# A change to a kernel

A Trainium2 kernel in Tile. Each change is traced through the code before it is run; then its result is given, and at the end why.

## The inputs

From the reference program:

~~~python
D_MODEL = 1024
BATCH = 1
SEQ = 512
DEPTH = 2
CHUNK = 64
N_MIXERS = 2
N_MAMBA = (DEPTH + 1) // 2
N_RWKV = DEPTH // 2
N_VRES = max(N_RWKV - 1, 0)
D_FF = 2816
FFN_HALF = 0.5
NORM_EPS = 1e-6
N_NORMS = 6
M_EXPAND = 2
M_D_INNER = M_EXPAND * D_MODEL
M_HEADDIM = 64
M_HEADS = M_D_INNER // M_HEADDIM
M_GROUPS = 8
M_HPG = M_HEADS // M_GROUPS
M_D_STATE = 128
M_D_CONV = 4
M_CONV_DIM = M_D_INNER + 2 * M_GROUPS * M_D_STATE
M_D_IN_PROJ = M_D_INNER + M_CONV_DIM + M_HEADS
M_DT_MIN = 0.001
M_DT_MAX = 0.1
M_NORM_EPS = 1e-5
R_HEAD = 64
R_HEADS = D_MODEL // R_HEAD
R_DECAY_LORA = 64
R_AAA_LORA = 64
R_MV_LORA = 32
R_GATE_LORA = 128
R_N_SHIFT = 6
R_LNX_EPS = 64e-5
R_L2_EPS = 1e-12
kernel_name = "hybrid_mamba2_rwkv7_macaron_sandwich"
_first_inputs = setup_inputs
_narrow_inputs = setup_inputs
~~~

The reference program's inputs, by name, type and shape:

~~~text
x: float32 [1, 512, 1024]
norms: float32 [2, 6, 1024]
ffn_w_in: float32 [2, 2, 1024, 5632]
ffn_w_out: float32 [2, 2, 2816, 1024]
m_in_proj: float32 [1, 1024, 6176]
m_conv_w: float32 [1, 4, 4096]
m_conv_b: float32 [1, 4096]
m_dt_bias: float32 [1, 32]
m_A_log: float32 [1, 32]
m_D: float32 [1, 32]
m_norm_w: float32 [1, 2048]
m_out_proj: float32 [1, 2048, 1024]
r_mix: float32 [1, 6, 1024]
r_w_rkv: float32 [1, 3, 1024, 1024]
r_w_o: float32 [1, 1024, 1024]
r_w0: float32 [1, 1024]
r_w1: float32 [1, 1024, 64]
r_w2: float32 [1, 64, 1024]
r_a0: float32 [1, 1024]
r_a1: float32 [1, 1024, 64]
r_a2: float32 [1, 64, 1024]
r_v0: float32 [0, 1024]
r_v1: float32 [0, 1024, 32]
r_v2: float32 [0, 32, 1024]
r_g1: float32 [1, 1024, 128]
r_g2: float32 [1, 128, 1024]
r_k_k: float32 [1, 1024]
r_k_a: float32 [1, 1024]
r_r_k: float32 [1, 16, 64]
r_lnx_w: float32 [1, 1024]
r_lnx_b: float32 [1, 1024]
~~~

## The kernel

This version passes the check below. Parts that the changes do not touch are left out, as marked.

~~~python
from contextlib import ExitStack
import numpy as np
import concourse.bass as bass
import concourse.bacc as bacc
import concourse.tile as tile
from concourse import mybir
from concourse.bass_utils import run_bass_kernel_spmd
F32 = mybir.dt.float32
F32R = mybir.dt.float32r
I32 = mybir.dt.int32
AF = mybir.ActivationFunctionType
ALU = mybir.AluOpType
PSUM = bass.MemoryType.PSUM
DRAM = bass.MemoryType.DRAM
P = 128
T = 512
HT = 256
HALF = (slice(0, 256), slice(256, 512))
SLAB = 1024
D = 1024
KD = D // P
DFF = 2816
KF = DFF // P
EPS = 1e-6
MG = 8
MH = 32
MEPS = 1e-5
# ... lines 28 to 33 left out
V_AL = V_DT + 1
V_MIX = V_AL + 32
V_W0 = V_MIX + 48
V_A0 = V_W0 + 8
V_KK = V_A0 + 8
V_KA = V_KK + 8
V_RK = V_KA + 8
V_LW = V_RK + 8
V_LB = V_LW + 8
V_END = V_LB + 8
# ... lines 44 to 47 left out
NP = 8
DECAY = float(np.exp(-0.5))
REPS = 64e-5
class Stream:
    def __init__(self, nc, raw, split, aps, ahead=6, split_ahead=4):
        self.nc, self.raw, self.split, self.aps = nc, raw, split, aps
        self.loaded, self.parts = [], []
        self.pos = 0
        self.ahead, self.split_ahead = ahead, split_ahead
# ... lines 57 to 69 left out
            hi = self.split.tile([P, SLAB], F32R, tag="whi", name=f"whi{i}")
            lo = self.split.tile([P, SLAB], F32R, tag="wlo", name=f"wlo{i}")
# ... lines 72 to 74 left out
    def pause_after(self, n):
        self.limit = self.pos + n
    def resume(self):
        self.limit = len(self.aps)
        self._load(self.pos + 3)
    def get(self):
        i = self.pos
        self.pos += 1
        self._load(i + self.ahead)
# ... lines 84 to 89 stand in the diff
        raise NotImplementedError
    def pre_x(self, hf, k):
        t, sl = self.t, HALF[hf]
        if hf == 0:
            if k == 0:
                self.x = []
                self.rs = t.slot("rs")
            self.x.append((t.slot("xh", F32R), t.slot("xl", F32R)))
# ... lines 98 to 107 left out
class Trunk:
    def __init__(self, ctx, tc, ins, out, plan=("ffn0", "mamba", "ffn1", "ffn2", "rwkv", "ffn3")):
        nc = self.nc = tc.nc
        self.tc, self.ins = tc, ins
        self.const = ctx.enter_context(tc.tile_pool(name="const", bufs=1))
        self.small = ctx.enter_context(tc.tile_pool(name="small", bufs=4))
        self.ps = ctx.enter_context(tc.tile_pool(name="ps", bufs=8, space=PSUM))
        self.dram = ctx.enter_context(tc.tile_pool(name="dram", bufs=1, space=DRAM))
        raw = ctx.enter_context(tc.tile_pool(name="raw", bufs=4))
        split = ctx.enter_context(tc.tile_pool(name="split", bufs=8))
# ... lines 118 to 121 left out
        self.stream = Stream(nc, raw, split, [ap for s in stages for ap in s.slabs()])
        self.h = [self.slot("h") for _ in range(KD)]
        x = ins["x"].rearrange("p (k t) -> p k t", k=KD)
        self.vec = self.const.tile([P, V_END], F32, tag="vec", name="vec")
        self.cst = self.const.tile([P, C_END], F32, tag="cst", name="cst")
        nc.scalar.dma_start(self.vec, ins["vec"])
        for hf in range(2):
# ... lines 129 to 131 left out
        self.ident = self.cst[:, C_ID:C_ID + P]
# ... lines 133 to 135 left out
        for hf in range(2):
# ... lines 137 to 140 left out
        for i, st in enumerate(stages):
            st.body(stages[i + 1] if i + 1 < len(stages) else Output(self, out))
    def slot(self, name, dtype=F32):
        return self.slots.tile([P, T], dtype, tag="s", name=name)
    def bank(self, name):
        return self.ps.tile([P, T], F32, tag="ps", name=name)
    def mm(self, out, lhsT, rhs, start, stop=True):
        self.nc.tensor.matmul(out, lhsT, rhs, start=start, stop=stop, skip_group_check=True)
    def mm3(self, out, w, x, start, stop):
        self.mm(out, w[0], x[0], start, False)
        self.mm(out, w[0], x[1], False, False)
        self.mm(out, w[1], x[0], False, stop)
    def parts(self, t):
        hh, hl = self.slot("hh", F32R), self.slot("hl", F32R)
        self.nc.scalar.copy(hh, t)
        self.nc.vector.tensor_tensor(out=hl, in0=t, in1=hh.bitcast(F32), op=ALU.subtract)
        return hh, hl
    def tt(self, out, a, b, op, eng=None):
        (eng or self.nc.vector).tensor_tensor(out=out, in0=a, in1=b, op=op)
    def stt(self, out, a, s, b, op0, op1):
        self.nc.vector.scalar_tensor_tensor(out=out, in0=a, scalar=s, in1=b, op0=op0, op1=op1)
    def rsqrt(self, y, x):
        nc = self.nc
        p, n = x.shape
        t = self.small.tile([P, 64], F32, tag="rs_t", name="rs_t")[:p, :n]
        g = self.small.tile([P, 64], F32, tag="rs_g", name="rs_g")[:p, :n]
        nc.vector.tensor_scalar(out=t.bitcast(I32), in0=x.bitcast(I32), scalar1=1, scalar2=None,
                                op0=ALU.logical_shift_right)
        nc.vector.tensor_scalar(out=g.bitcast(I32), in0=t.bitcast(I32), scalar1=-1.0, scalar2=float(0x5F3759DF),
                                op0=ALU.mult, op1=ALU.add)
        for it in range(3):
            self.tt(t, g, g, ALU.mult)
            self.stt(t, t, -0.5, x, ALU.mult, ALU.mult)
            self.stt(y if it == 2 else g, t, 1.5, g, ALU.add, ALU.mult)
    def rows(self, acc, rb, ssq, nb, mean, eps):
        for b in range(nb):
            for j, s in enumerate(ssq):
                self.mm(acc[:, b:b + 1], s[:, b * P:(b + 1) * P], self.ones[:, 0:1],
                        start=(b == 0 and j == 0), stop=(j == len(ssq) - 1))
        ms = self.small.tile([P, 32], F32, tag="ms", name="ms")[:, :nb]
        self.nc.vector.tensor_scalar(out=ms, in0=acc[:, :nb], scalar1=mean, scalar2=eps, op0=ALU.mult, op1=ALU.add)
        r = self.small.tile([P, 32], F32, tag="rr", name="rr")[:, :nb]
        self.rsqrt(r, ms)
        for b in range(nb):
            self.mm(rb[:, b * P:(b + 1) * P], r[:, b:b + 1].broadcast_to([P, P]), self.ident, start=(b == 0))
# ... lines 186 to 203 stand in the diff
        tg = [self.slot("tg") for _ in range(4)]
        sq = self.slot("sq")
        for mp in range(4):
            a = acc[mp]
            if mp == 0:
                nc.scalar.square(sq, a)
            else:
                s2 = self.slot("sq2")
                nc.scalar.square(s2, a)
                self.tt(sq, sq, s2, ALU.add, nc.vector if mp == 3 else nc.gpsimd)
            for j in range(2):
                k = 2 * mp + j
                nc.vector.tensor_scalar(out=tg[mp][:, j * HT:(j + 1) * HT], in0=a[:, j * HT:(j + 1) * HT],
                                        scalar1=self.vec[:, gi * 8 + k: gi * 8 + k + 1], scalar2=None, op0=ALU.mult)
        if hf == 0:
            self.new_rs()
        b = self.rs_bank
        rb = self.rows(b[:, :8], b[:, HT:], [sq[:, :HT], sq[:, HT:]], 2, 1.0 / D / scale ** 2, EPS / scale ** 2)
        for k in range(KD):
            t = tg[k // 2][:, (k % 2) * HT:(k % 2 + 1) * HT]
# ... lines 224 to 230 stand in the diff
            ms = slice(m * P, (m + 1) * P)
            self.mm3(o, [a[:, ms] for a in w], [a[:, HALF[hf]] for a in x], k == 0 and m % 2 == 0, k == nk - 1)
        for k in range(nk - tail):
            w = self.stream.get()
            x = get(k)
            for m in range(KD):
                for hf in range(2):
                    mm(hf, m, k, w, x)
# ... lines 239 to 247 stand in the diff
            nxt.pre_rs(hf)
    def proj(self, outs, x, t0, n, m=P, step=P, first=True):
        for k in range(KD):
            for o, w, c in outs:
                self.mm3(o, [a[:, c + k * step: c + k * step + m] for a in w], [a[:, t0:t0 + n] for a in x[k]],
                         first and k == 0, k == KD - 1)
# ... lines 254 to 261 left out
class Ffn(Stage):
    HEAD = 2
# ... lines 264 to 266 left out
    def head(self, hf):
# ... lines 268 to 271 left out
        banks = [t.bank("head") for _ in range(self.HEAD)]
# ... lines 273 to 290 left out
        for hf in range(2):
# ... lines 292 to 301 left out
class Mamba(Stage):
    def slabs(self):
        ins = self.t.ins
# ... lines 305 to 321 left out
        sm = lambda nm: t.small.tile([P, P], F32, tag="sp_" + nm, name=nm, bufs=1)[:, :n]
        e, s, q, p = sm("e"), sm("s"), sm("q"), sm("p")
        t.stt(e, x, -1.0, x, ALU.mult, ALU.max)
        nc.scalar.activation(e, e, AF.Exp, scale=-1.0)
# ... lines 326 to 335 left out
    def body(self, nxt):
        t, nc = self.t, self.nc
        vec, rs = t.vec, self.rs
        sm = lambda nm: t.small.tile([P, P], F32, tag="m_" + nm, name=nm, bufs=1)
# ... lines 340 to 348 left out
        pt = t.bank("dtT")
# ... lines 350 to 364 left out
        pr = t.bank("acumr")
        for c in range(4):
            t.mm(pr[:MH, c * P:(c + 1) * P], da[:, c * MH:(c + 1) * MH], t.tri, c == 0)
        ar = t.slot("ar")
# ... lines 369 to 382 left out
        def project(g):
            res = []
            for s in range(3):
                if g == 0 and s == 0:
                    raws = raw0
                else:
                    raws = []
                    for i in range(2):
                        o = t.bank("pj")
                        t.proj([(o, t.stream.get(), 0)], self.x, 0, T)
                        r = t.slot("raw")
                        t.tt(r, o, rs, ALU.mult)
                        raws.append(r)
                        if i == 0:
                            yield None
                for i, r in enumerate(raws):
                    if s == 0:
                        res.append(conv(r, 16 + 8 * i + g))
                    elif s == 1:
                        res.append(conv(r, 2 * g + i))
                    else:
                        nc.scalar.activation(r, r, AF.Silu)
                        res.append(r)
                yield None
            yield res
        def ssd(g, Bf, Cf, x0, x1, z0, z1):
# ... lines 409 to 469 left out
            for q, (xf, zf) in enumerate(((x0, z0), (x1, z1))):
# ... lines 471 to 486 left out
                s2 = t.slot("sq")
# ... lines 488 to 493 left out
            rb = t.rows(t.bank("g_acc"), t.bank("g_rb"), [sqs[0]], 4, 1.0 / 256, MEPS)
# ... lines 495 to 500 left out
        for g in range(MG + 1):
# ... lines 502 to 506 left out
            if prev is not None:
                for _ in prev:
                    pass
            prev = ssd(g, *cur) if cur is not None else None
        def get(k):
            y = t.slot("yn")
            nc.sync.dma_start(y, yn_d[k])
# ... lines 514 to 570 stand in the diff
        td = t.dram.tile([P, 2, 32, 32], F32, tag="rtd", name="rtd")
# ... lines 572 to 632 stand in the diff
        for tag in ("whi", "wlo"):
            z = t.stream.split.tile([P, SLAB], F32, tag=tag, name="abd")
            nc.gpsimd.memset(z, 0.0)
            abd.append(z)
        def lora2(rows, i):
            o = t.bank("lora2")
# ... lines 639 to 692 stand in the diff
            for c2 in range(2):
                for bb in range(2):
                    for j in range(2):
                        dst = am[2 * bb + j][c2 * 64:c2 * 64 + 64, :].rearrange("p (s t) -> p s t", s=16)
                        nc.sync.dma_start(dst, gsrc[c2, bb][:, j * 16:(j + 1) * 16, bb * 32:bb * 32 + 32])
            tm = [t.stream.raw.tile([P, 32, 32], F32, tag="raw", name="tm") for _ in range(2)]
# ... lines 699 to 705 left out
            for s in range(1, 31):
                n = 31 - s
                for b in range(2):
# ... lines 709 to 712 left out
                    t.tt(tm[b][:, 0:s, s + 1:], tm[b][:, 0:s, s + 1:], t3, ALU.add)
                yield
            for b in range(2):
                nc.sync.dma_start(td[:, b], tm[b])
            rt = [t.slot("rt") for _ in range(2)]
            for j in range(2):
                nc.vector.tensor_copy(rt[j].rearrange("p (t s) -> p t s", t=16),
# ... lines 720 to 755 stand in the diff
            z2 = [t.stream.raw.tile([P, SLAB], F32, tag="raw", name="arb") for _ in range(2)]
            for z in z2:
                nc.gpsimd.memset(z, 0.0)
            arb.append([z2[j // 2][:, (j % 2) * T:(j % 2 + 1) * T] for j in range(4)])
            tz.append([t.slot("tz") for _ in range(2)])
            for z in tz[-1]:
                nc.gpsimd.memset(z, 0.0)
        sb = [t.slot("S") for _ in range(2)]
        for z in sb:
            nc.gpsimd.memset(z, 0.0)
        ys = [t.slot("y") for _ in range(NP)]
# ... lines 767 to 786 stand in the diff
                for bb in range(2):
                    dst = tzz[c2][ha * 64 + bb * 32:ha * 64 + bb * 32 + 32].rearrange("p (j t) -> p j t", j=8)
                    nc.sync.dma_start(dst[:, :, bb * 32:bb * 32 + 32],
# ... lines 790 to 810 stand in the diff
                for c2 in range(2):
                    t.mm(pv[c2 * 64:c2 * 64 + 64, il * P:(il + 1) * P], ls(vs[4 * gq + il], 2 * cq + c2), cmat, il == 0)
            for c2 in range(2):
                hv, ha = slice(c2 * 64, c2 * 64 + 64), slice(64 - c2 * 64, P - c2 * 64)
# ... lines 815 to 857 stand in the diff
                rv = rk[:, il * P:(il + 1) * P]
# ... lines 859 to 955 stand in the diff
    a["x"] = f("x")[0].T.reshape(KD, P, T).transpose(1, 0, 2).reshape(P, KD * T)
    a["win"] = f("ffn_w_in").reshape(4, KD, P, 2, KF, P).transpose(0, 4, 3, 2, 1, 5).reshape(4, 2 * KF, P, KD * P)
    a["wout"] = f("ffn_w_out").reshape(4, KF, P, D)
    w = f("m_in_proj")[0]
    a["mdt"] = w[:, 6144:].reshape(KD, P, MH).transpose(1, 0, 2).reshape(P, KD * MH)
    tiles = w[:, :6144].reshape(KD, P, 48, P).transpose(2, 1, 0, 3)
# ... lines 962 to 980 left out
    sl = lambda v: v.reshape(KD, P, -1).transpose(1, 0, 2).reshape(P, -1)
# ... lines 982 to 999 left out
        np.eye(P, dtype=np.float32), np.ones((P, P), np.float32), np.triu(np.ones((P, P), np.float32)),
# ... lines 1001 to 1005 left out
    ins = {k: nc.dram_tensor(f"in_{k}_dram", v.shape, mybir.dt.from_np(v.dtype), kind="ExternalInput").ap()
           for k, v in arrays.items()}
# ... lines 1008 to 1013 left out
~~~

## The check

Each version is built for the chip and then run in the instruction-level simulator with its race detector on. The run must end, and the outputs must be finite and agree with the reference within bounds. A version can fail by a data race, a semaphore race, a deadlock, NaN or inf, wrong values, a read of memory that it has not written, or a refusal by the build. The simulator fills memory that was never written with NaN and refuses most reads of bytes that still belong to an earlier tile. Tile gives a tile its slot at its first write; tiles of one tag take their slots in the order in which the code first writes them, while other ready work may be reordered; a deadlock over slots is found when the kernel is built.

## Change 1, to the kernel above

~~~diff
--- before.py
+++ after.py
@@ -84,6 +84,7 @@
         self._split(i + self.split_ahead)
         return self.parts[i]
 class Stage:
+    TAIL = 4
     def __init__(self, t, gi, scale):
         self.t, self.nc, self.gi, self.scale = t, t.nc, gi, scale
     def slabs(self):
@@ -186,18 +187,18 @@
         return rb
     def new_rs(self):
         self.rs_bank = self.bank("rs_bank")
-    def h_rstd(self, sl):
+    def h_rstd(self, sl, fast=False):
         nc = self.nc
-        sq = self.slot("sq")
+        sqs = []
         for k in range(KD):
-            if k == 0:
-                nc.scalar.square(sq[:, :HT], self.h[0][:, sl])
+            s2 = self.slot("sq")[:, :HT]
+            nc.scalar.square(s2, self.h[k][:, sl])
+            if k % 2 if fast and k < 6 else k and not fast:
+                self.tt(sqs[-1], sqs[-1], s2, ALU.add, nc.gpsimd)
             else:
-                s2 = self.slot("sq2")
-                nc.scalar.square(s2[:, :HT], self.h[k][:, sl])
-                self.tt(sq[:, :HT], sq[:, :HT], s2[:, :HT], ALU.add, nc.gpsimd)
+                sqs.append(s2)
         b = self.rs_bank
-        return self.rows(b[:, :8], b[:, HT:], [sq], 2, 1.0 / D, EPS)
+        return self.rows(b[:, :8], b[:, HT:], sqs, 2, 1.0 / D, EPS)
     def post_norm(self, hf, acc, gi, scale, nxt):
         nc = self.nc
         sl = HALF[hf]
@@ -224,7 +225,8 @@
             self.tt(t, t, rb, ALU.mult)
             self.tt(self.h[k][:, sl], self.h[k][:, sl], t, ALU.add, nc.vector if k == 0 else nc.gpsimd)
             nxt.pre_x(hf, k)
-    def out_phase(self, get, nk, gi, scale, nxt, tail=4):
+    def out_phase(self, get, nk, gi, scale, nxt, tail=0):
+        tail = tail or nxt.TAIL
         acc = [[self.bank(f"acc{hf}{mp}") for mp in range(4)] for hf in range(2)]
         def mm(hf, m, k, w, x):
             o = acc[hf][m // 2][:, (m % 2) * HT:(m % 2 + 1) * HT]
@@ -239,9 +241,9 @@
         ws = [self.stream.get() for _ in range(tail)]
         xs = [get(k) for k in range(nk - tail, nk)]
         for hf in range(2):
-            for m in range(KD):
-                for i in range(tail):
-                    mm(hf, m, nk - tail + i, ws[i], xs[i])
+            steps = [(m, i) for m in range(KD) for i in range(tail)]
+            for m, i in sorted(steps, key=lambda s: s[1]) if tail == nk and hf == 0 else steps:
+                mm(hf, m, nk - tail + i, ws[i], xs[i])
             self.post_norm(hf, acc[hf], gi, scale, nxt)
         for hf in range(2):
             nxt.head(hf)
@@ -514,57 +516,61 @@
             return t.parts(y)
         t.out_phase(get, 2 * MG, self.gi + 1, self.scale, nxt)
 class Rwkv(Stage):
+    HEAD = 4
+    TAIL = 6
     def slabs(self):
         ins = self.t.ins
         k, r, v = ([ins["rkrv"][8 * m + j] for j in range(8)] for m in range(3))
         (w1, a1, g1), (w2a2, g2) = ([ins[n][j] for j in range(c)] for n, c in (("rl1", 3), ("rl2", 2)))
-        return k[:4] + [w1] + k[4:6] + [a1] + k[6:] + [w2a2] + r + v + [g1, g2] + [ins["rwo"][j] for j in range(8)]
+        return k[:6] + [w1] + k[6:] + [a1, w2a2] + r + v[:2] + [g1] + v[2:] + [g2] + [ins["rwo"][j] for j in range(8)]
     def pre_x(self, hf, k):
         pass
     def pre_rs(self, hf):
         pass
     def mix1(self, i, k, sl, hh, hl):
-        t = self.t
-        m = t.slot("xm")[:, sl]
-        t.stt(m, self.dl[k][:, sl], t.vec[:, V_MIX + i * 8 + k: V_MIX + i * 8 + k + 1], self.u[k][:, sl],
-              ALU.mult, ALU.add)
-        self.nc.scalar.copy(hh[:, sl], m)
-        t.tt(hl[:, sl], m, hh[:, sl].bitcast(F32), ALU.subtract, self.nc.vector if k % 3 == 0 else self.nc.gpsimd)
-    def mixed(self, i):
+        t, u = self.t, self.u[k]
+        c = i * 8 + k
+        a, b = max(sl.start, 1), sl.stop
+        m = t.slot("xm")
+        self.nc.scalar.mul(m[:, sl], u[:, sl], self.om[:, c:c + 1])
+        t.stt(m[:, a:b], u[:, a - 1:b - 1], t.vec[:, V_MIX + c:V_MIX + c + 1], m[:, a:b], ALU.mult, ALU.add)
+        self.nc.scalar.copy(hh[:, sl], m[:, sl])
+        t.tt(hl[:, sl], m[:, sl], hh[:, sl].bitcast(F32), ALU.subtract, self.nc.gpsimd if k % 2 else self.nc.vector)
+    def pair(self):
+        return self.t.slot("xmh", F32R), self.t.slot("xml", F32R)
+    def mixed(self, i, ks=range(KD)):
         res = []
-        for k in range(KD):
-            res.append((self.t.slot("xmh", F32R), self.t.slot("xml", F32R)))
+        for k in ks:
+            res.append(self.pair())
             self.mix1(i, k, slice(0, T), *res[-1])
         return res
     def low(self, out, i, first, last):
         t, w = self.t, self.t.stream.get()
         for k in range(KD):
-            x = t.slot("xmh", F32R), t.slot("xml", F32R)
+            x = self.pair()
             self.mix1(i, k, slice(0, T), *x)
             t.mm3(out, [a[:, k * P:(k + 1) * P] for a in w], x, first and k == 0, last and k == KD - 1)
     def head(self, hf):
         t = self.t
         t0, sl = hf * HT, HALF[hf]
         if hf == 0:
-            self.hw = [t.stream.get() for _ in range(2)]
+            self.hw = [t.stream.get() for _ in range(self.HEAD)]
+            self.om = t.small.tile([P, 48], F32, tag="om", name="om", bufs=1)
+            self.nc.vector.tensor_scalar(out=self.om, in0=t.vec[:, V_MIX:V_MIX + 48], scalar1=-1.0, scalar2=1.0,
+                                         op0=ALU.mult, op1=ALU.add)
             self.u = [t.slot("u") for _ in range(KD)]
-            self.dl = [t.slot("dl") for _ in range(KD)]
-            self.xk = [(t.slot("xmh", F32R), t.slot("xml", F32R)) for _ in range(KD)]
-            self.pk = [t.bank("pk") for _ in range(2)]
-        rb = t.h_rstd(sl)
+            self.xk = [self.pair() for _ in range(KD)]
+            self.pk = [t.bank("pk") for _ in range(self.HEAD)]
+        rb = t.h_rstd(sl, True)
         for k in range(KD):
-            u, d = self.u[k], self.dl[k]
-            t.stt(u[:, sl], t.h[k][:, sl], t.vec[:, self.gi * 8 + k: self.gi * 8 + k + 1], rb, ALU.mult, ALU.mult)
-            a = max(t0, 1)
-            t.tt(d[:, a:t0 + HT], u[:, a - 1:t0 + HT - 1], u[:, a:t0 + HT], ALU.subtract)
-            if hf == 0:
-                self.nc.vector.tensor_scalar(out=d[:, 0:1], in0=u[:, 0:1], scalar1=-1.0, scalar2=None, op0=ALU.mult)
+            t.stt(self.u[k][:, sl], t.h[k][:, sl], t.vec[:, self.gi * 8 + k: self.gi * 8 + k + 1], rb, ALU.mult, ALU.mult)
             self.mix1(2, k, sl, *self.xk[k])
         t.proj([(o[:, sl], w, 0) for o, w in zip(self.pk, self.hw)], self.xk, t0, HT, first=hf == 0)
     def body(self, nxt):
         t, nc = self.t, self.nc
         vec = t.vec
-        ps, ls = (lambda i, v: vec[:, v + i: v + i + 1]), lambda z, c: z[:, c * 64:(c + 1) * 64]
+        ps = lambda i, v: vec[:, v + i: v + i + 1]
+        ls = lambda z, c: z[:, c * 64:(c + 1) * 64]
         h_d = t.dram.tile([KD, P, T], F32, tag="rh", name="rh")
         k_d = t.dram.tile([NP, P, T], F32, tag="rk", name="rk")
         gd = t.dram.tile([P, 4, NP, P], F32, tag="rgd", name="rgd")
@@ -572,61 +578,71 @@
         rd = t.dram.tile([P, 32, 32], F32, tag="rrd", name="rrd")
         ard = t.dram.tile([4, 2, P, 4, 256], F32, tag="rard", name="rard")
         bkd = t.dram.tile([4, 2, P, 4, 256], F32, tag="rbkd", name="rbkd")
-        for k in range(KD):
-            nc.gpsimd.dma_start(h_d[k], t.h[k])
         rc = []
         for j in range(3):
             z = t.slot("rc")
-            nc.gpsimd.dma_start(z, t.ins["rcst"][:, j * T:(j + 1) * T])
+            nc.sync.dma_start(z, t.ins["rcst"][:, j * T:(j + 1) * T])
             rc.append(z)
+        for k in range(KD):
+            nc.sync.dma_start(h_d[k], t.h[k])
         scan_mask = rc[0]
         m_ab, m_g = rc[1][:, 0:P], rc[1][:, P:P + 256]
         bones, cmat, sel = rc[2][:, 0:P], rc[2][:, P:2 * P], rc[2][:, 2 * P:2 * P + 2]
-        ka1 = t.small.tile([P, 8], F32, tag="ka1", name="ka1", bufs=1)
-        nc.vector.tensor_scalar(out=ka1, in0=vec[:, V_KA:V_KA + 8], scalar1=-1.0, scalar2=1.0, op0=ALU.mult, op1=ALU.add)
+        sm = lambda nm, n: t.small.tile([P, n], F32, tag=nm, name=nm, bufs=1)
+        hka, ka1, hwa = sm("hka", 8), sm("ka1", 8), sm("hwa", 16)
+        nc.vector.tensor_scalar(out=hka, in0=vec[:, V_KA:V_KA + 8], scalar1=0.5, scalar2=None, op0=ALU.mult)
+        nc.vector.tensor_scalar(out=ka1, in0=hka, scalar1=-1.0, scalar2=1.0, op0=ALU.mult, op1=ALU.add)
+        nc.vector.tensor_scalar(out=hwa, in0=vec[:, V_W0:V_W0 + 16], scalar1=0.5, scalar2=None, op0=ALU.mult)
         epc = t.small.tile([P, NP, 8], F32, tag="epc", name="epc", bufs=1)
-        kss = t.small.tile([P, 64], F32, tag="kss", name="kss", bufs=1)
-        t.stream.pause_after(26)
-        def col_sums(acc, j, sq, first):
-            for b in range(4):
-                t.mm(acc[:, 8 * j + 2 * b: 8 * j + 2 * b + 2], sq[:, b * P:(b + 1) * P], sel, first and b == 0)
-        def head_rows(r, j):
-            rb = t.bank("hrow")
-            for b in range(4):
+        kss = sm("kss", 64)
+        t.stream.split_ahead = 3
+        t.stream.pause_after(24)
+        def col_sums(acc, j, sq, b0, nb, first):
+            for b in range(nb):
+                c = 8 * j + 2 * (b0 + b)
+                t.mm(acc[:, c:c + 2], sq[:, b * P:(b + 1) * P], sel, first and b == 0)
+        def head_rows(out, r, j, b0, nb):
+            for b in range(nb):
                 for h in range(2):
-                    c = 8 * j + 2 * b + h
-                    t.mm(rb[h * 64:h * 64 + 64, b * P:(b + 1) * P], r[:, c:c + 1].broadcast_to([P, 64]),
+                    c = 8 * j + 2 * (b0 + b) + h
+                    t.mm(out[h * 64:h * 64 + 64, b * P:(b + 1) * P], r[:, c:c + 1].broadcast_to([P, 64]),
                          t.ident, b == 0)
-            return rb
-        def key_out(ip, banks):
-            acc = t.bank("kacc")
-            for j in range(2):
-                i = 2 * ip + j
-                k, sq = t.slot("k"), t.slot("sq")
-                nc.scalar.copy(k, banks[j])
-                nc.scalar.activation(sq, banks[j], AF.Square, scale=ps(i, V_KK))
-                nc.sync.dma_start(k_d[i], k)
-                col_sums(acc, j, sq, j == 0)
-            nc.vector.tensor_scalar(out=kss[:, ip * 16:(ip + 1) * 16], in0=acc[:, :16], scalar1=1e-24, scalar2=None, op0=ALU.max)
-        def pair_proj(x):
-            b = [t.bank("pj") for _ in range(2)]
-            ws = [t.stream.get() for _ in range(2)]
-            t.proj([(o, w, 0) for o, w in zip(b, ws)], x, 0, T)
-            return b
-        key_out(0, self.pk)
+            return out
+        def key_out(i, bank):
+            k, sq = t.slot("k"), t.slot("sq")
+            nc.scalar.copy(k, bank)
+            nc.scalar.activation(sq, bank, AF.Square, scale=ps(i, V_KK))
+            nc.sync.dma_start(k_d[i], k)
+            return sq
+        def project(x):
+            o = t.bank("pj")
+            t.proj([(o, t.stream.get(), 0)], x, 0, T)
+            return o
+        sqs = [key_out(i, self.pk[i]) for i in range(4)]
+        o = project(self.xk)
+        sqs.append(key_out(4, o))
+        kacc = t.bank("kacc")
+        for i in range(4):
+            col_sums(kacc, i, sqs[i], 0, 4, i == 0)
+        o = project(self.xk)
+        sqs.append(key_out(5, o))
         pw = t.bank("lora")
-        b1 = pair_proj(self.xk)
         self.low(pw, 1, True, False)
-        key_out(1, b1)
-        b2 = pair_proj(self.xk)
+        o = project(self.xk)
+        sqs.append(key_out(6, o))
+        for i in (4, 5):
+            col_sums(kacc, i, sqs[i], 0, 4, False)
+        o = project(self.xk)
+        sqs.append(key_out(7, o))
         self.low(pw, 4, False, True)
+        for i in (6, 7):
+            col_sums(kacc, i, sqs[i], 0, 4, False)
         hid = t.slot("lh")
         nc.scalar.activation(hid[0:64], pw[0:64], AF.Tanh)
         nc.scalar.copy(hid[64:P], pw[64:P])
         wah = t.parts(hid)
-        key_out(2, b2)
-        key_out(3, pair_proj(self.xk))
-        kr_n = t.small.tile([P, 64], F32, tag="krn", name="krn", bufs=1)
+        nc.vector.tensor_scalar(out=kss, in0=kacc[:, :64], scalar1=1e-24, scalar2=None, op0=ALU.max)
+        kr_n = sm("krn", 64)
         t.rsqrt(kr_n, kss)
         w2a2 = t.stream.get()
         abd = []
@@ -639,54 +655,60 @@
             t.mm3(o, [a[rows, i * P:(i + 1) * P] for a in w2a2], [a[rows, :] for a in wah], True, True)
             return o
         c8 = lambda z: z.rearrange("p (c t) -> p c t", c=8)
-        st = {}
+        qs = lambda z: z.rearrange("p (q s t) -> p q s t", q=4, s=2)
+        near = lambda z: z.rearrange("p (q s t) -> p q s t", q=4, s=4)[:, :, 1:3, :]
+        far = lambda z: z.rearrange("p (q s t) -> p q s t", q=4, s=4)[:, :, ::3, :]
+        st, ks = {}, {}
+        def load_k(i):
+            ks[i] = t.slot("k")
+            nc.sync.dma_start(ks[i], k_d[i])
         def decay(i):
-            sg, al, k = t.slot("sg"), t.slot("al"), t.slot("k")
-            nc.sync.dma_start(k, k_d[i])
-            nc.scalar.activation(sg, lora2(slice(0, 64), i), AF.Sigmoid, bias=ps(i, V_W0))
-            nc.scalar.activation(al, lora2(slice(64, P), i), AF.Sigmoid, bias=ps(i, V_A0))
+            sg, al = t.slot("sg"), t.slot("al")
+            nc.scalar.activation(sg, lora2(slice(0, 64), i), AF.Tanh, scale=0.5, bias=hwa[:, i:i + 1])
+            nc.scalar.activation(al, lora2(slice(64, P), i), AF.Tanh, scale=0.5, bias=hwa[:, 8 + i:9 + i])
+            nc.vector.tensor_scalar(out=sg, in0=sg, scalar1=1.0, scalar2=None, op0=ALU.add)
             nc.vector.tensor_tensor_scan(out=sg, data0=scan_mask, data1=sg, initial=0.0, op0=ALU.mult, op1=ALU.add)
             e = t.slot("ep")
-            nc.scalar.activation(e, sg, AF.Exp, scale=-DECAY)
-            nc.scalar.activation(sg, sg, AF.Exp, scale=DECAY)
+            nc.scalar.activation(e, sg, AF.Exp, scale=-0.5 * DECAY)
+            nc.scalar.activation(sg, sg, AF.Exp, scale=0.5 * DECAY)
             nc.vector.tensor_copy(epc[:, i, :], c8(e)[:, :, 63])
-            st[i] = k, al, e, sg
-        def chunks(dst, i, off):
-            return dst[:, i // 4, :, i % 4, off:off + 64].transpose([1, 0, 2])
+            st[i] = al, e, sg
         def operands(i, pr):
-            k, al, e, en = st[i]
-            e3 = c8(e)
-            kr, at, m, rt = (t.slot(n) for n in ("kr", "at", "m", "rt"))
-            t.stt(kr, k, ps(i, V_KK), head_rows(kr_n, i), ALU.mult, ALU.mult)
-            t.tt(rt, pr, e, ALU.mult)
-            a3, k3 = c8(at), c8(kr)
-            t.stt(a3[:, :, 1:], k3[:, :, 1:], -1.0, e3[:, :, :63], ALU.mult, ALU.mult)
-            nc.vector.tensor_scalar(out=a3[:, :, 0:1], in0=k3[:, :, 0:1], scalar1=-1.0, scalar2=None, op0=ALU.mult)
-            b4 = abd[i % 2].rearrange("p (c h t) -> p c h t", c=8, h=2)
+            al, e, en = st.pop(i)
+            k = ks.pop(i)
+            ar = t.stream.split.tile([P, SLAB], F32, tag="whi", name="ars")
+            bk = t.stream.split.tile([P, SLAB], F32, tag="wlo", name="bks")
+            kr = t.slot("kr")
+            t.stt(kr, k, ps(i, V_KK), head_rows(t.bank("hrow"), kr_n, i, 0, 4), ALU.mult, ALU.mult)
+            a4, k4, e4 = near(ar), qs(kr), qs(e)
+            for s in range(2):
+                t.stt(a4[:, :, s, 1:], k4[:, :, s, 1:], -1.0, e4[:, :, s, :63], ALU.mult, ALU.mult)
+            nc.vector.tensor_scalar(out=a4[:, :, :, 0:1], in0=k4[:, :, :, 0:1], scalar1=-1.0, scalar2=None, op0=ALU.mult)
+            b5 = abd[i % 2].rearrange("p (q s h t) -> p q s h t", q=4, s=2, h=2)
             for h in range(2):
                 hp = slice(h * 64, h * 64 + 64)
-                nc.scalar.copy(b4[hp, :, h, :], a3[hp])
-            nc.vector.tensor_scalar(out=m, in0=al, scalar1=ps(i, V_KA), scalar2=ka1[:, i:i + 1], op0=ALU.mult, op1=ALU.add)
-            t.tt(al, al, kr, ALU.mult)
-            t.tt(al, al, en, ALU.mult)
+                nc.scalar.copy(b5[hp, :, :, h, :], a4[hp])
+            m = t.slot("m")
+            nc.vector.tensor_scalar(out=m, in0=al, scalar1=hka[:, i:i + 1], scalar2=ka1[:, i:i + 1], op0=ALU.mult, op1=ALU.add)
+            t.stt(al, al, 1.0, kr, ALU.add, ALU.mult)
+            for s in range(2):
+                t.stt(near(bk)[:, :, s], qs(al)[:, :, s], 0.5, qs(en)[:, :, s], ALU.mult, ALU.mult)
+            t.tt(far(ar), qs(pr), e4, ALU.mult)
             t.tt(m, m, k, ALU.mult, nc.gpsimd)
-            t.tt(m, m, en, ALU.mult, nc.gpsimd)
-            for c2 in range(2):
-                nc.sync.dma_start(chunks(ard, i, 192 * c2), c8(rt)[:, c2::2, :])
-                nc.sync.dma_start(chunks(ard, i, 64 + 64 * c2), a3[:, c2::2, :])
-                nc.sync.dma_start(chunks(bkd, i, 64 + 64 * c2), c8(al)[:, c2::2, :])
-                nc.sync.dma_start(chunks(bkd, i, 192 * c2), c8(m)[:, c2::2, :])
+            t.tt(far(bk), qs(m), qs(en), ALU.mult, nc.gpsimd)
+            for d, z in ((ard, ar), (bkd, bk)):
+                nc.sync.dma_start(d[:, i // 4, :, i % 4, :].transpose([1, 0, 2]), z.rearrange("p (q x) -> p q x", q=4))
+            st[i] = bk
         def gram(i):
-            al, bd = st[i][1], abd[i % 2]
+            bk, bd = st.pop(i), abd[i % 2]
             pm = t.bank("gram")
             for c in range(8):
                 c2, cq = c % 2, c // 2
-                t.mm(pm[c2 * 64:c2 * 64 + 64, cq * P:(cq + 1) * P], ls(al, c), bd[:, c * P:(c + 1) * P], cq == 0)
+                t.mm(pm[c2 * 64:c2 * 64 + 64, cq * P:(cq + 1) * P], near(bk)[:, cq, c2, :], bd[:, c * P:(c + 1) * P], cq == 0)
             gs = t.slot("gs")
             c4 = lambda z: z.rearrange("p (c t) -> p c t", c=4)
             t.tt(c4(gs), c4(pm), m_ab.unsqueeze(1).broadcast_to([P, 4, P]), ALU.mult)
             nc.sync.dma_start(gd[:, :, i, :], c4(gs))
-            del st[i]
         def invert():
             am = [t.slot("am") for _ in range(4)]
             gsrc = gd.rearrange("(c b s) q i (h t) -> c b (q i h) s t", c=2, b=2, h=2)
@@ -720,36 +742,39 @@
                                       tm[0][:, :, j * 16:(j + 1) * 16].transpose([0, 2, 1]))
                 nc.sync.dma_start(rd[:, j * 16:(j + 1) * 16, :], rt[j].rearrange("p (t s) -> p t s", t=16))
             yield
-        x, vs, pr = self.mixed(0), [], {}
+        x, xv, vs, pr = self.mixed(0), [], [], {}
         inv = None
+        load_k(0)
         for n in range(2 * NP):
+            if n + 1 < NP:
+                load_k(n + 1)
             if 0 <= n - 2 < NP:
                 gram(n - 2)
             if n == NP + 2:
                 inv = invert()
+            if n < NP:
+                decay(n)
+            if n >= 5 and len(xv) < KD:
+                xv += self.mixed(3, range(2 * n - 10, 2 * n - 8))
+            o = project(x if n < NP else xv)
             if 0 <= n - 1 < NP:
                 operands(n - 1, pr.pop(n - 1))
-            if n < NP:
-                decay(n)
-            if n == NP:
-                x = self.mixed(3)
-            o = t.bank("pj")
-            t.proj([(o, t.stream.get(), 0)], x, 0, T)
             if n < NP:
                 pr[n] = o
             else:
                 v = t.slot("v")
                 nc.scalar.copy(v, o)
                 vs.append(v)
-            for _ in range(7 if inv else 0):
+            if n == NP + 1:
+                pg = t.bank("lorag")
+                self.low(pg, 5, True, True)
+                hid = t.slot("lg")
+                nc.scalar.activation(hid, pg, AF.Sigmoid)
+                gh = t.parts(hid)
+            for _ in range(6 if inv else 0):
                 next(inv, None)
         for _ in inv:
             pass
-        pg = t.bank("lorag")
-        self.low(pg, 5, True, True)
-        hid = t.slot("lg")
-        nc.scalar.activation(hid, pg, AF.Sigmoid)
-        gh = t.parts(hid)
         ident = t.ident
         arb, tz = [], []
         for b in range(2):
@@ -767,20 +792,23 @@
         tsrc = td.rearrange("(c q i h) b s t -> c q i h b s t", c=2, q=4, h=2)
         rsrc = rd.rearrange("(c q i h) s t -> c q i h s t", c=2, q=4, h=2)
         units = {}
-        def prep(cq, gq):
-            un = units[cq, gq] = {}
-            bd, tzz = arb[gq], tz[gq]
-            ar, bk = [], []
+        part = lambda z, il: z[il // 2][:, (il % 2) * 256:(il % 2 + 1) * 256]
+        def load(cq, gq):
+            un = units[cq, gq] = {"ar": [], "bk": []}
             for j in range(2):
-                for lst, src, nm in ((ar, ard, "ar"), (bk, bkd, "bk")):
+                for nm, src in (("ar", ard), ("bk", bkd)):
                     z = t.slot(nm)
                     nc.sync.dma_start(z.rearrange("p (i x) -> p i x", i=2), src[cq, gq, :, 2 * j:2 * j + 2, :])
-                    lst.append(z)
+                    un[nm].append(z)
             for il in range(4):
                 for h in range(2):
                     hp = slice(64 * h, 64 * h + 64)
-                    nc.sync.dma_start(bd[il][hp].rearrange("p (c h t) -> p c h t", c=2, h=2)[:, :, h, :],
+                    nc.sync.dma_start(arb[gq][il][hp].rearrange("p (c h t) -> p c h t", c=2, h=2)[:, :, h, :],
                                       ard[cq, gq, hp, il, :].rearrange("p (c t) -> p c t", c=2))
+        def prep(cq, gq):
+            un = units[cq, gq]
+            ar, bk, bd, tzz = un["ar"], un.pop("bk"), arb[gq], tz[gq]
+            un["tz"] = tzz
             r11 = t.slot("r11")
             for c2 in range(2):
                 ha = 1 - c2
@@ -790,21 +818,19 @@
                                       tsrc[c2, cq, gq * 4:gq * 4 + 4, :, bb].rearrange("i h s t -> s (i h) t"))
                 nc.sync.dma_start(r11[ha * 64:ha * 64 + 32, :256].rearrange("p (j t) -> p j t", j=8),
                                   rsrc[c2, cq, gq * 4:gq * 4 + 4].rearrange("i h s t -> s (i h) t"))
-            un["ar"], un["tz"] = ar, tzz
-            part = lambda z, il: z[il // 2][:, (il % 2) * 256:(il % 2 + 1) * 256]
             gs = []
             g4 = [t.stream.split.tile([P, SLAB], F32, tag="whi" if gq else "wlo", name="G") for _ in range(2)]
             for il in range(4):
                 pm = t.bank("gram2")
                 for c2 in range(2):
                     t.mm(pm[:, c2 * 256:(c2 + 1) * 256], part(bk, il)[:, c2 * P:(c2 + 1) * P],
-                            bd[il][:, c2 * 256:(c2 + 1) * 256], c2 == 0)
+                         bd[il][:, c2 * 256:(c2 + 1) * 256], c2 == 0)
                 g = g4[il // 2][:, (il % 2) * T:(il % 2 + 1) * T]
                 v = lambda z: z.rearrange("p (c h x) -> p c h x", c=2, h=2)
                 t.tt(v(g), v(pm), m_g.rearrange("p (c x) -> p c x", c=2).unsqueeze(2).broadcast_to([P, 2, 2, P]), ALU.mult)
                 gs.append(g)
+                yield
             un["G"] = gs
-            yield
             sav = [t.slot("sav") for _ in range(2)]
             pv = t.bank("vT")
             for il in range(4):
@@ -815,43 +841,15 @@
                 nc.scalar.copy(sav[c2][hv], pv[hv])
                 nc.gpsimd.memset(sav[c2][ha], 0.0)
             un["sav"] = sav
+            yield
             bh = []
             for j in range(2):
                 z = t.slot("bh")
                 v = lambda z: z.rearrange("p (i c x) -> p i c x", i=2, c=2)
                 i0 = 4 * gq + 2 * j
                 t.tt(v(z), v(bk[j]), epc[:, i0:i0 + 2, 2 * cq:2 * cq + 2].unsqueeze(3).broadcast_to([P, 2, 2, P]),
-                        ALU.mult, nc.gpsimd)
+                     ALU.mult, nc.gpsimd)
                 bh.append(z)
-            bt = []
-            for c2 in range(2):
-                pb = t.bank("bT")
-                for il in range(4):
-                    nc.tensor.transpose(pb[:, il * P:(il + 1) * P], part(bh, il)[:, c2 * P:(c2 + 1) * P], ident)
-                z = t.slot("bt")
-                nc.scalar.copy(z, pb)
-                bt.append(z)
-            un["bt"] = bt
-            yield
-            pz = t.bank("Z")
-            for c2 in range(2):
-                r0 = (1 - c2) * 64
-                for j in range(8):
-                    g0 = c2 * 256 + (j % 2) * P + (1 - c2) * 64 + 32
-                    t.mm(pz[r0 + 32:r0 + 64, j * 32:(j + 1) * 32], gs[j // 2][r0:r0 + 32, g0:g0 + 32],
-                            r11[r0:r0 + 32, j * 32:(j + 1) * 32], j == 0)
-            z = t.slot("z")
-            pt = t.bank("T12")
-            for c2 in range(2):
-                r0 = (1 - c2) * 64
-                nc.scalar.copy(z[r0 + 32:r0 + 64, :256], pz[r0 + 32:r0 + 64, :256])
-                for j in range(8):
-                    t.mm(pt[r0:r0 + 32, j * 32:(j + 1) * 32], z[r0 + 32:r0 + 64, j * 32:(j + 1) * 32],
-                            tzz[c2][r0 + 32:r0 + 64, j * 64 + 32:j * 64 + 64], j == 0)
-                nc.vector.tensor_copy(tzz[c2][r0:r0 + 32].rearrange("p (j t) -> p j t", j=8)[:, :, 32:],
-                                      pt[r0:r0 + 32, :256].rearrange("p (j t) -> p j t", j=8))
-            yield
-            po = t.bank("bonus")
             rk = t.slot("rk")
             for il in range(4):
                 i = 4 * gq + il
@@ -859,97 +857,148 @@
                 for c2 in range(2):
                     o = 192 * c2
                     t.stt(rv[:, c2 * 64:c2 * 64 + 64], part(ar, il)[:, o:o + 64], ps(i, V_RK), part(bk, il)[:, o:o + 64],
-                             ALU.mult, ALU.mult)
+                          ALU.mult, ALU.mult)
+            yield
+            pz = t.bank("Z")
+            for c2 in range(2):
+                r0 = (1 - c2) * 64
+                for j in range(8):
+                    g0 = c2 * 256 + (j % 2) * P + (1 - c2) * 64 + 32
+                    t.mm(pz[r0 + 32:r0 + 64, j * 32:(j + 1) * 32], gs[j // 2][r0:r0 + 32, g0:g0 + 32],
+                         r11[r0:r0 + 32, j * 32:(j + 1) * 32], j == 0)
+            z = t.slot("z")
+            for c2 in range(2):
+                r0 = (1 - c2) * 64
+                nc.scalar.copy(z[r0 + 32:r0 + 64, :256], pz[r0 + 32:r0 + 64, :256])
+            yield
+            bt = []
+            for c2 in range(2):
+                pb = t.bank("bT")
+                for il in range(4):
+                    nc.tensor.transpose(pb[:, il * P:(il + 1) * P], part(bh, il)[:, c2 * P:(c2 + 1) * P], ident)
+                b = t.slot("bt")
+                nc.scalar.copy(b, pb)
+                bt.append(b)
+                yield
+            un["bt"] = bt
+            pt = t.bank("T12")
+            for c2 in range(2):
+                r0 = (1 - c2) * 64
+                for j in range(8):
+                    t.mm(pt[r0:r0 + 32, j * 32:(j + 1) * 32], z[r0 + 32:r0 + 64, j * 32:(j + 1) * 32],
+                         tzz[c2][r0 + 32:r0 + 64, j * 64 + 32:j * 64 + 64], j == 0)
+            for c2 in range(2):
+                r0 = (1 - c2) * 64
+                nc.vector.tensor_copy(tzz[c2][r0:r0 + 32].rearrange("p (j t) -> p j t", j=8)[:, :, 32:],
+                                      pt[r0:r0 + 32, :256].rearrange("p (j t) -> p j t", j=8))
+            yield
+            po = t.bank("bonus")
             t.mm(po, bones, rk, True)
             for il in range(4):
                 vt = vs[4 * gq + il][:, cq * P:(cq + 1) * P]
                 t.tt(vt, vt, po[:, il * P:(il + 1) * P], ALU.mult)
             un["y"] = t.slot("yt")
             yield
-        def chain(cq, gq, c2):
+        def chain(cq, gq):
             un = units[cq, gq]
-            n = 2 * cq + c2
-            ha, hr = slice(64 - c2 * 64, P - c2 * 64), slice(c2 * 64, c2 * 64 + 64)
             s = sb[gq]
-            gs, sav, yt = un["G"], un["sav"][c2], un["y"]
-            xy = t.bank("xy")
+            gs, yt = un["G"], un["y"]
+            v3 = lambda z: z.rearrange("p (i x) -> p i x", i=4)
+            hcol = lambda j: slice(j * 64, j * 64 + 64)
+            for c2 in range(2):
+                n = 2 * cq + c2
+                ha, hr = slice(64 - c2 * 64, P - c2 * 64), slice(c2 * 64, c2 * 64 + 64)
+                gcol = lambda j, k: slice(c2 * 256 + (j % 2) * P + k * 64, c2 * 256 + (j % 2) * P + k * 64 + 64)
+                sav = un["sav"][c2]
+                xy = t.bank("xy")
+                for il in range(4):
+                    a = un["ar"][il // 2][:, (il % 2) * 256 + c2 * P:(il % 2) * 256 + (c2 + 1) * P]
+                    t.mm(xy[:, il * P:(il + 1) * P], a, s[:, il * P:(il + 1) * P], il == 0)
+                sd = t.slot("sd")
+                t.tt(v3(sd), v3(s), epc[:, 4 * gq:4 * gq + 4, n].unsqueeze(2).broadcast_to([P, 4, P]), ALU.mult, nc.gpsimd)
+                for j in range(8):
+                    t.mm(xy[ha, hcol(j)], gs[j // 2][:, gcol(j, 1 - c2)], sav[:, hcol(j)], False)
+                xs = t.slot("xs")
+                nc.scalar.copy(xs, xy)
+                yield
+                psa = t.bank("sa")
+                for j in range(8):
+                    t.mm(psa[ha, hcol(j)], un["tz"][c2][:, hcol(j)], xs[:, hcol(j)], j == 0)
+                nc.vector.tensor_copy(sav[ha], psa[ha])
+                yield
+                pss = t.bank("sp")
+                for il in range(4):
+                    cs = slice(il * P, (il + 1) * P)
+                    t.mm(pss[:, cs], un["bt"][c2][:, cs], sav[:, cs], il == 0)
+                for h in range(2):
+                    q = lambda z: v3(z)[h * 64:h * 64 + 64, :, h * 64:h * 64 + 64]
+                    t.tt(q(s), q(sd), q(pss), ALU.add)
+                yield
+                for j in range(8):
+                    t.mm(xy[hr, hcol(j)], gs[j // 2][:, gcol(j, c2)], sav[:, hcol(j)], False)
+                nc.scalar.copy(yt[hr], xy[hr])
+                yield
+            py = t.bank("yT")
             for il in range(4):
-                a = un["ar"][il // 2][:, (il % 2) * 256 + c2 * P:(il % 2) * 256 + (c2 + 1) * P]
-                t.mm(xy[:, il * P:(il + 1) * P], a, s[:, il * P:(il + 1) * P], il == 0)
-            sd = t.slot("sd")
-            v3 = lambda z: z.rearrange("p (i x) -> p i x", i=4)
-            t.tt(v3(sd), v3(s), epc[:, 4 * gq:4 * gq + 4, n].unsqueeze(2).broadcast_to([P, 4, P]), ALU.mult, nc.gpsimd)
-            hcol = lambda j: slice(j * 64, j * 64 + 64)
-            gcol = lambda j, k: slice(c2 * 256 + (j % 2) * P + k * 64, c2 * 256 + (j % 2) * P + k * 64 + 64)
-            for j in range(8):
-                t.mm(xy[ha, hcol(j)], gs[j // 2][:, gcol(j, 1 - c2)], sav[:, hcol(j)], False)
-            yield
-            xs = t.slot("xs")
-            nc.scalar.copy(xs, xy)
-            psa = t.bank("sa")
-            for j in range(8):
-                t.mm(psa[ha, hcol(j)], un["tz"][c2][:, hcol(j)], xs[:, hcol(j)], j == 0)
-            yield
-            nc.vector.tensor_copy(sav[ha], psa[ha])
-            pss = t.bank("sp")
+                nc.tensor.transpose(py[:, il * P:(il + 1) * P], yt[:, il * P:(il + 1) * P], ident)
             for il in range(4):
-                cs = slice(il * P, (il + 1) * P)
-                t.mm(pss[:, cs], un["bt"][c2][:, cs], sav[:, cs], il == 0)
-            for h in range(2):
-                q = lambda z: v3(z)[h * 64:h * 64 + 64, :, h * 64:h * 64 + 64]
-                t.tt(q(s), q(sd), q(pss), ALU.add)
-            yield
-            for j in range(8):
-                t.mm(xy[hr, hcol(j)], gs[j // 2][:, gcol(j, c2)], sav[:, hcol(j)], False)
-            nc.scalar.copy(yt[hr], xy[hr])
-            yield
-            if c2 == 1:
-                py = t.bank("yT")
+                nc.vector.tensor_copy(ys[4 * gq + il][:, cq * P:(cq + 1) * P], py[:, il * P:(il + 1) * P])
+            del units[cq, gq]
+            yield
+        xo = []
+        def finish(hf):
+            sl = HALF[hf]
+            acc = t.bank("vacc")
+            for gq in range(2):
                 for il in range(4):
-                    nc.tensor.transpose(py[:, il * P:(il + 1) * P], yt[:, il * P:(il + 1) * P], ident)
-                for il in range(4):
-                    nc.vector.tensor_copy(ys[4 * gq + il][:, cq * P:(cq + 1) * P], py[:, il * P:(il + 1) * P])
-                del units[cq, gq]
-            yield
-        def drain(gens):
-            gens = list(gens)
-            while gens:
-                gens = [g for g in gens if next(g, g) is not g]
-        drain([prep(0, 0), prep(0, 1)])
-        for cq in range(4):
-            for c2 in range(2):
-                g = [chain(cq, 0, c2), chain(cq, 1, c2)]
-                drain(g)
-            if cq < 3:
-                drain([prep(cq + 1, 0), prep(cq + 1, 1)])
-            if cq == 2:
+                    i = 4 * gq + il
+                    sq = t.slot("sq")[:, :HT]
+                    nc.scalar.square(sq, ys[i][:, sl])
+                    col_sums(acc, i, sq, 0, 2, i == 0)
+                    if il % 2:
+                        yield
+            ms, r = (t.small.tile([P, 64], F32, tag=nm, name=nm) for nm in ("ms64", "rr64"))
+            nc.vector.tensor_scalar(out=ms, in0=acc[:, :64], scalar1=1.0 / 64, scalar2=REPS, op0=ALU.mult, op1=ALU.add)
+            t.rsqrt(r, ms)
+            yield
+            for i in range(NP):
+                y = ys[i][:, sl]
+                b = t.bank("fin")
+                t.mm3(b[:, :HT], [a[:, i * P:(i + 1) * P] for a in g2], [a[:, sl] for a in gh], True, True)
+                t.tt(y, y, head_rows(b[:, HT:], r, i, 0, 2), ALU.mult)
+                nc.vector.tensor_scalar(out=y, in0=y, scalar1=ps(i, V_LW), scalar2=ps(i, V_LB), op0=ALU.mult, op1=ALU.add)
+                t.tt(y, y, vs[i][:, sl], ALU.add, nc.gpsimd)
+                t.tt(y, y, b[:, :HT], ALU.mult)
+                if hf == 0:
+                    xo.append(self.pair())
+                nc.scalar.copy(xo[i][0][:, sl], y)
+                t.tt(xo[i][1][:, sl], y, xo[i][0][:, sl].bitcast(F32), ALU.subtract)
+                yield
+        us = [(cq, gq) for cq in range(4) for gq in range(2)]
+        load(*us[0])
+        load(*us[1])
+        for _ in prep(*us[0]):
+            pass
+        for j, u in enumerate(us):
+            if j + 2 < NP:
+                load(*us[j + 2])
+            if j + 1 < NP:
+                side = prep(*us[j + 1])
+            else:
                 t.stream.resume()
-        g2 = t.stream.get()
+                g2 = t.stream.get()
+                side = finish(0)
+            for _ in chain(*u):
+                next(side, None)
+            for _ in side:
+                pass
+        for _ in finish(1):
+            pass
         for k in range(KD):
             t.h[k] = t.slot("h")
-            nc.gpsimd.dma_start(t.h[k], h_d[k])
-        outs = []
-        for gq in range(2):
-            acc = t.bank("vacc")
-            for il in range(4):
-                sq = t.slot("sq")
-                nc.scalar.square(sq, ys[4 * gq + il])
-                col_sums(acc, il, sq, il == 0)
-            ms = t.small.tile([P, 32], F32, tag="ms", name="ms")
-            nc.vector.tensor_scalar(out=ms, in0=acc[:, :32], scalar1=1.0 / 64, scalar2=REPS, op0=ALU.mult, op1=ALU.add)
-            r = t.small.tile([P, 32], F32, tag="rr", name="rr")
-            t.rsqrt(r, ms)
-            for il in range(4):
-                i = 4 * gq + il
-                y = ys[i]
-                t.tt(y, y, head_rows(r, il), ALU.mult)
-                nc.vector.tensor_scalar(out=y, in0=y, scalar1=ps(i, V_LW), scalar2=ps(i, V_LB), op0=ALU.mult, op1=ALU.add)
-                t.tt(y, y, vs[i], ALU.add, nc.gpsimd)
-                pg = t.bank("gate")
-                t.mm3(pg, [a[:, i * P:(i + 1) * P] for a in g2], gh, True, True)
-                t.tt(y, y, pg, ALU.mult)
-                outs.append(y)
-        t.out_phase(lambda k: t.parts(outs[k]), KD, self.gi + 1, self.scale, nxt)
+            nc.sync.dma_start(t.h[k], h_d[k])
+        t.stream.split_ahead = 4
+        t.out_phase(lambda k: xo[k], KD, self.gi + 1, self.scale, nxt, tail=KD)
 def layouts(inputs):
     f = lambda n: np.asarray(inputs[n])
     a = {}
~~~

### Trace

1. Hunks, in order.
- `Stage.TAIL = 4`.
- `h_rstd`: list `sqs` of [P,256] tiles, `fast` pairing, more matmuls into `rs_bank`.
- `out_phase`: `tail` from `nxt.TAIL`; i-major order when `tail == nk`, `hf == 0`.
- `Rwkv.slabs`, `mix1`, `head`: new slab order, `om`, `dl` dropped, 4 `pk` banks.
- Body start: sync DMAs, `hka/ka1/hwa`, `pause_after(24)`, new `col_sums`/`head_rows` arguments, one `kacc` bank.
- `decay/operands/gram`: Tanh for Sigmoid, `ars`/`bks` in tags whi/wlo, `near`/`far` views.
- Main loop: `load_k`, `xv` built early, `lorag` moved to n=9.
- `load` split from `prep`; `prep` reordered.
- `chain` merges both c2; new `finish(hf)` with banks `vacc`, `fin`, small tags `ms64`, `rr64`; driver over `us`; `tail=KD`.

2. `h_rstd`. The test parses as `(k % 2) if (fast and k < 6) else (k and not fast)`. Fast: k=0,2,4 append, 1,3,5 add, 6,7 append, five tiles holding all eight squares. Slow: k=0 appends, the rest add. In `rows`, `start=(b == 0 and j == 0)`. The Trainium skill, PSUM — Partial Sum Buffer, states that the first-matmul flag clears the written-bits of the whole bank but not the data. Column 1 therefore overwrites on j=0 and accumulates afterwards. `s[:, 128:256]` fits the 256-wide slice.

3. Do the slabs match the gets? `head` takes k0..k3. The body takes k4, k5, w1, k6, k7, a1, w2a2 (7), r0..r7 at n=0..7, v0 at n=8, v1 then g1 at n=9, v2..v7. That is 7+8+8+1 = 24, equal to `pause_after(24)`; g2 follows `resume()`. The order equals the list.

4. `mix1`. Old: u + mix·(prev − u). New: u·(1−mix) + prev·mix, column 0 left at u·(1−mix), which matches the old `d[:,0] = -u`. For hf=1, a=256 reads u[:,255:511], written in hf=0 and just before. `om` is written in `head(0)` before the first call. `xv`: n=5 gives range(0,2), n=8 gives range(6,8), complete before `project(xv)` at n=8.

5. `kacc`. `col_sums(kacc, i, sq, 0, 4, ..)` writes c = 8i+2b, two columns each, b=0..3. Columns 8i..8i+7 for i=0..7 cover 0..63, all that `kacc[:, :64]` reads. Only i=0, b=0 starts, so later columns overwrite. Even if 4 `pk`, `pj`, `kacc` and `lora` were all live at once, that is within 8, and each `pk` frees after `key_out`.

6. Tanh algebra. Sigmoid(x) = ½(1+tanh(x/2)); `hwa` is half of V_W0..V_A0+8, contiguous since `V_A0 = V_W0 + 8`. `sg` = 1+tanh is scanned and the Exp scale halved. m = ½ka·th + (1 − ½ka) equals the old al·ka + 1 − ka. b = (th+1)·kr·0.5·en. All agree.

7. Views. Per 256-column group, `near` is s=1,2 (offsets 64, 128) and `far` is s=0,3 (0, 192), the old `64+64*c2` and `192*c2`. Together they write all 1024 columns before the DMA; the DRAM view is [P,4,256], as is `z.rearrange`. `t.tt(far(ar), qs(pr), e4)` runs on VectorE with one PSUM input. The GpSimd ops touch SBUF only.

8. Slots of whi/wlo (8 each). In the loop: `abd`, `w2a2`, current slab, 3 ahead, `ars` or `bks` = 7. `bks(n-1)` is released by `gram` at the top of trip n+1, before `bks(n)` is written. With `tail=KD`, eight `ws` need all slots; g2 is freed by `finish(1)` and G by the last chain, neither depending on `ws`. Slabs split further ahead wait for the hf=1 matmuls, which need only `acc[1]` and `xo`. No cycle appears. With TAIL=6, the first `k` slabs wait likewise for matmuls preceding `head`.

9. `out_phase` order. For hf=0, i=0 runs m=0 (start) then m=1 (bits clear, overwrite). For hf=1, m=0 runs all i, then m=1 overwrites columns 256.. cleared by m=0's start. Both sums are right.

10. `load`/`prep` lifetime. `load(us[j+2])` rewrites `arb[gq]` of unit j; `prep(us[j])` was drained in trip j−1 by `for _ in side`, so its `gram2` reads come first in the code and Tile orders the overwrite after them. `prep(us[j+1])` writes `tz` of the other gq than the running chain. The four `arb` tiles fill the raw pool; the last reader is `prep(us[7])` in trip 6, ahead of `resume()` in trip 7. `finish(0)` reads `ys[i][:, 0:256]` and `vs`, finished by cq=0,1.

11. `finish`: does `acc` hold everything that is read? The writer is `col_sums(acc, i, sq, 0, 2, i == 0)`, with c = 8j + 2(b0+b), b=0,1.
- i=0: columns 0:2, 2:4.
- i=1: 8:10, 10:12.
- i=4: 32:34, 34:36.
- i=7: 56:58, 58:60.
Columns 8i+4..8i+7 have no writer under the name `vacc`. The reader is `tensor_scalar(out=ms, in0=acc[:, :64], ...)`, spanning all 64 columns. The start flag clears bits only, and no memset precedes it. So 32 columns (128 bytes per partition) are read unwritten. The 8-slot `ps` pool has cycled through hundreds of tiles by then, many written across columns 4..7 (`acc`, `pj`, `gram2`), so these bytes still belong to an earlier tile, which the simulator refuses. The old code wrote b=0..3 for j=0..3 and read exactly `[:, :32]`. `head_rows(.., r, i, 0, 2)` later uses only columns 8i..8i+3, so outputs would not depend on the gap, but the read itself happens on every schedule, first in `finish(0)` during the last chain.

12. Bank `fin`. `mm3` fills `b[:, :HT]`; `head_rows` then starts in `b[:, HT:]`, clearing bits while the gate data stays, and nothing accumulates there again. Both readers are VectorE after the matmuls. Closed.

13. Space. The small pool grows by `ms64` and `rr64` (4×256 B each) plus `om`, `hka`, `hwa`, about 2.3 KiB. The `slots` pool size is left out, so neither the SBUF total nor a slot deadlock (about 50 live "s" tiles at n=7 with `x`, `xv`, `u`, and again in `finish(0)` with `xo`) can be decided. Whether `nc.scalar.mul` takes a [P,1] operand, the Trainium skill covers only for ACTIVATE: ScalarE: Activation LUTs allows a per-partition pointer scale.

14. Weighing. A build refusal for space or a slot deadlock would come earlier, but no printed line shows one. Indices, algebra and PSUM flags close in steps 2 to 10 and 12. The read of `acc[:, :64]` in step 11 is certain on every schedule. The forecast is that the build succeeds and the run stops at that VectorE read of unwritten, stale PSUM columns in `finish(0)`.

Verdict before the run: it reads memory that it has not written, or goes out of bounds (chance of passing: 6 in 100).

### Result

The version read memory that it had not written, or went out of bounds.

~~~text
RuntimeError: Attempt to read data for psum tensor vacc_18071 (id: 499) accessed memory that's potentially conflicting with
  - sp_17939 (line 147, 
~~~

## Trying a fix

Step 11 found this fault. `vacc_18071` is the bank `acc` of `finish`, read through `acc[:, :64]`; `sp_17939`, made at line 147 in `bank`, is an earlier `pss` bank of `chain`, whose bytes remain in the 32 columns that `col_sums` skips.

~~~diff
--- before.py
+++ after.py
@@ -955,9 +955,9 @@
                     sq = t.slot("sq")[:, :HT]
                     nc.scalar.square(sq, ys[i][:, sl])
-                    col_sums(acc, i, sq, 0, 2, i == 0)
+                    col_sums(acc, i // 2, sq, 2 * (i % 2), 2, i == 0)
                     if il % 2:
                         yield
-            ms, r = (t.small.tile([P, 64], F32, tag=nm, name=nm) for nm in ("ms64", "rr64"))
-            nc.vector.tensor_scalar(out=ms, in0=acc[:, :64], scalar1=1.0 / 64, scalar2=REPS, op0=ALU.mult, op1=ALU.add)
+            ms, r = (t.small.tile([P, 32], F32, tag=nm, name=nm) for nm in ("ms64", "rr64"))
+            nc.vector.tensor_scalar(out=ms, in0=acc[:, :32], scalar1=1.0 / 64, scalar2=REPS, op0=ALU.mult, op1=ALU.add)
             t.rsqrt(r, ms)
             yield
@@ -966,5 +966,5 @@
                 b = t.bank("fin")
                 t.mm3(b[:, :HT], [a[:, i * P:(i + 1) * P] for a in g2], [a[:, sl] for a in gh], True, True)
-                t.tt(y, y, head_rows(b[:, HT:], r, i, 0, 2), ALU.mult)
+                t.tt(y, y, head_rows(b[:, HT:], r, i // 2, 2 * (i % 2), 2), ALU.mult)
                 nc.vector.tensor_scalar(out=y, in0=y, scalar1=ps(i, V_LW), scalar2=ps(i, V_LB), op0=ALU.mult, op1=ALU.add)
                 t.tt(y, y, vs[i][:, sl], ALU.add, nc.gpsimd)
~~~

Both helpers now compute c = 4i + 2b, so the eight heads pairs fill columns 0 to 31 without a gap, and exactly those are read. The slices of `sq` and of the `fin` bank use only b and stay as they were. No tile is added and two shrink. The run had passed the build, so space and slots are settled; what remains is a value error or a race in the steps after this read. Chance of passing: 86 in 100.

The patched version passed the check.

The pass confirms that the read of unwritten columns is gone and that the outputs agree (the patched version was not run on a chip). The patch cures the fault. It adds no order and gives up nothing of the change. The index inside `col_sums` and `head_rows` could have been packed instead. No run tested any hunk alone.

## Why change 1 failed

The deciding rule is the check's: most reads of bytes that still belong to an earlier tile are refused, this VectorE read among them, whatever later uses the values. Before the change, `acc[:, :32]` was protected because its four tiles were summed in four blocks each, which fills the stride of 8 columns. The reading call is likely `finish(0)`; the message does not name the half.

Only the checker objects. The Trainium skill, PSUM — Partial Sum Buffer, states that unwritten bytes of the bank keep old data and stay readable. The stale columns pass elementwise into `r`, and `head_rows` takes only columns 8i..8i+3.

The trace in hindsight. Step 11 decided it: its count of columns and its cause hold. The stale owner was `sp`, a tile outside the examples that step 11 listed.

The run reached the simulator, which settles the doubts of step 13: no refusal for space, no slot deadlock, and `nc.scalar.mul` with a [P,1] operand was built. Steps 8 and 10 rested partly on left-out lines of `Stream`, and the count of about 50 live tiles in step 13 was an estimate. The failing run stopped before outputs were compared, so the algebra of steps 4 and 6 is supported by the simulator pass of the patched version.

To carry over. When a helper that writes strided columns of a PSUM bank is reused with fewer blocks per tile, list the columns it writes and compare them with every slice that a later instruction reads.
